# A change to a kernel

A Trainium2 kernel in Tile for eight cores. Each change is traced through the code before it is run; then its result is given, and at the end why.

## The inputs

From the reference program:

~~~python
D_MODEL = 1024
BATCH = 1
SEQ = 512
DEPTH = 2
MEM_LEN = 256
D_FF = 2816
D_CONV = 512
CONV_WIDTH = 31
D_SGU = 512
SGU_GROUPS = 4
SGU_CHUNK = 128
SGU_GROUP_DIM = D_SGU // SGU_GROUPS
NSA_HEADS = 8
NSA_KV_GROUPS = 2
NSA_HEADS_PER_GROUP = NSA_HEADS // NSA_KV_GROUPS
NSA_HEAD_DIM = 64
CMP_LEN = 32
CMP_STRIDE = 16
SEL_BLOCK = 64
TOP_N = 16
WINDOW = 512
Q_BLOCK = 128
X_HEADS = 4
X_HEAD_DIM = 128
N_BRANCHES = 3
NEG_INF = -1e30
FORCE_SCORE = 1e4
EPS = 1e-6
COLS_CONV = 2 * D_CONV
COLS_SGU = 2 * D_SGU
COLS_Q = NSA_HEADS * NSA_HEAD_DIM
COLS_KV = 3 * 2 * NSA_KV_GROUPS * NSA_HEAD_DIM
COLS_NSA_GATE = NSA_HEADS * 3
COLS_MERGE = N_BRANCHES * D_MODEL
IN_COLS = COLS_CONV + COLS_SGU + COLS_Q + COLS_KV + COLS_NSA_GATE + COLS_MERGE
SPLITS = [COLS_CONV,
          COLS_CONV + COLS_SGU,
          COLS_CONV + COLS_SGU + COLS_Q,
          COLS_CONV + COLS_SGU + COLS_Q + COLS_KV,
          COLS_CONV + COLS_SGU + COLS_Q + COLS_KV + COLS_NSA_GATE]
~~~

The reference program's inputs, by name, type and shape, before any split over the cores:

~~~text
x: bfloat16 [1, 512, 1024]
mem: bfloat16 [1, 256, 1024]
norm_ffn1: bfloat16 [2, 1024]
ffn1_wi: bfloat16 [2, 1024, 5632]
ffn1_wo: bfloat16 [2, 2816, 1024]
norm_mix: bfloat16 [2, 1024]
w_in: bfloat16 [2, 1024, 6424]
conv_w: bfloat16 [2, 31, 512]
conv_b: bfloat16 [2, 512]
conv_ln_g: bfloat16 [2, 512]
conv_ln_b: bfloat16 [2, 512]
conv_out: bfloat16 [2, 512, 1024]
sgu_norm: bfloat16 [2, 512]
sgu_ws: bfloat16 [2, 4, 128, 128]
sgu_b: bfloat16 [2, 4, 128]
sgu_out: bfloat16 [2, 512, 1024]
nsa_q_norm: bfloat16 [2, 64]
nsa_k_norm: bfloat16 [2, 3, 64]
cmp_pe: bfloat16 [2, 2, 32, 64]
cmp_w1: bfloat16 [2, 2, 2048, 64]
cmp_w2: bfloat16 [2, 2, 64, 64]
nsa_out: bfloat16 [2, 512, 1024]
w_out: bfloat16 [2, 1024, 1024]
norm_xattn: bfloat16 [2, 1024]
mem_norm: bfloat16 [2, 1024]
xq: bfloat16 [2, 1024, 512]
xkv: bfloat16 [2, 1024, 1024]
xq_norm: bfloat16 [2, 128]
xk_norm: bfloat16 [2, 128]
xo: bfloat16 [2, 512, 1024]
norm_ffn2: bfloat16 [2, 1024]
ffn2_wi: bfloat16 [2, 1024, 5632]
ffn2_wo: bfloat16 [2, 2816, 1024]
~~~

## The kernel

This version passes the check below. Parts that the changes do not touch are left out, as marked.

~~~python
import ml_dtypes
import numpy as np
import concourse.bass as bass
from concourse import mybir
from concourse.kernels.custom_comms.mesh import (
    tile_mesh_allgather_device,
    tile_mesh_alltoall_device,
)
A = mybir.ActivationFunctionType
OP = mybir.AluOpType
AX = mybir.AxisListType
BF = mybir.dt.bfloat16
# ... lines 13 to 18 stand in the diff
TH = 256
TS = 32
EPS = 1e-6
# ... lines 22 to 35 left out
def _tables():
# ... lines 37 to 45 left out
    id2 = np.concatenate([np.eye(64), np.eye(64)], 0).astype(np.float32)
# ... lines 47 to 51 left out
        rows[h, 0] = sl * 256 * (pos // 256)
        rows[h, 1] = sl * (pos % 256)
    return tab, rows
# ... lines 55 to 61 stand in the diff
    pid = nc.sync.partition_id()
    pools = {}
    import contextlib
    with contextlib.ExitStack() as st:
        def sb(name, bufs=1):
            return st.enter_context(tc.sbuf_pool(name=name, bufs=bufs))
        cp = sb("const")
        wp = sb("weights")
        stp = sb("state")
        ap = sb("act", 1)
        xp = sb("xchg", 1)
        sm = sb("small", 2)
        rq = sb("rsqrt", 1)
        ps_mm = st.enter_context(tc.psum_pool(name="ps_mm", bufs=3))
        ps_s = st.enter_context(tc.psum_pool(name="ps_s", bufs=1))
# ... lines 77 to 83 stand in the diff
            return ps_x.tile([128, 512], F32, name=name, tag="sm")
        def small16(name, dt=HF):
            return ps_x.tile([128, 1024], dt, name=name, tag="sm")
        def rsq(out, x, eps, scale=1.0):
            P, n = out.shape[0], out.shape[1]
# ... lines 89 to 99 stand in the diff
        dma(out=tab[:], in_=tab_d[:, :])
        ident, dmask, triu = tab[:, 0:128], tab[:, 128:256], tab[:, 256:384]
        cmask, id2, validb = tab[:, 384:512], tab[:, 512:576], tab[:, 576:580]
# ... lines 103 to 119 left out
        gT = [{} for _ in range(L)]
        for l in range(L):
            for key, rws, width in (("a", G1R, 128), ("b", G2R, 64)):
# ... lines 123 to 132 left out
                pt = small16(f"gps{key}{l}", BF)
# ... lines 134 to 160 left out
        def load_mid(l):
            w = {}
            win = ins["w_in"]
            wch = wp.tile([128, 8, 704], BF, name=f"wch{l}", tag="wch")
            wtk = wp.tile([128, 8, 387], BF, name=f"wtk{l}", tag="wtk")
            def cols(dst, o, off, n):
                dma(out=dst[:, :, o:o + n], in_=win[l, :, bass.ds(off, n)].rearrange("(k p) n -> p k n", p=128))
            kv = 2560
            grp = (pid // 4) * 64
            cols(wtk, 0, pid * 64 + 2048, 64)
            cols(wtk, 64, grp + kv + 2 * 128, 64)
            cols(wtk, 128, grp + kv + 4 * 128, 64)
            cols(wtk, 192, pid * 3 + 3328, 3)
            cols(wtk, 195, grp + kv + 3 * 128, 64)
# ... lines 175 to 190 stand in the diff
            dma(out=pe[:], in_=ins["cmp_pe"][l].rearrange("i l d -> (i l) d"))
            cwr = wp.tile([16, 128], BF, name=f"cwr{l}", tag="cwr")
            V.memset(cwr[:], 0.0)
            dma(out=cwr[0:15, :].rearrange("i (e c) -> i e c", e=2), in_=ins["conv_w"][l, 0:30, :].rearrange("(i e) c -> i e c", e=2))
            dma(out=cwr[15:16, 0:64], in_=ins["conv_w"][l, 30:31, :])
            wsr = wp.tile([128, 128], BF, name=f"wsr{l}", tag="wsr")
            dma(out=wsr[:], in_=ins["sgu_ws"][l, bass.ds(pid // 2, 1)].rearrange("a t s -> (a t) s"))
            sbr = wp.tile([1, 128], BF, name=f"sbr{l}", tag="sbr")
# ... lines 199 to 206 stand in the diff
            for i, nm in enumerate(("conv_out", "sgu_out", "nsa_out", "xo")):
                t_ = w3[:, i] if i < 3 else xo[:]
                for kk in range(0, 4, 2):
                    dma(out=t_[:, kk:kk + 2, :], in_=ins[nm][l, kk * 128:(kk + 2) * 128, :].rearrange("(k p) n -> p k n", p=128))
                w[nm] = t_
            wout = wp.tile([128, 8, 1024], BF, name=f"wout{l}", tag="wout")
            for kk in range(0, 8, 2):
                dma(out=wout[:, kk:kk + 2, :], in_=ins["w_out"][l, kk * 128:(kk + 2) * 128, :].rearrange("(k p) n -> p k n", p=128))
            w["w_out"] = wout
            xq = wp.tile([128, 8, 512], BF, name=f"xq{l}", tag="xq")
            for kk in range(0, 8, 4):
                dma(out=xq[:, kk:kk + 4, :], in_=ins["xq"][l, kk * 128:(kk + 4) * 128, :].rearrange("(k p) n -> p k n", p=128))
            w["xq"] = xq
        def prep_mid(l, w):
            pt = small16(f"cwps{l}", BF)
            PE.transpose(pt[:, 0:16], w["cwr"][:, :], ident[:16, :16])
            cwT = wp.tile([128, 16], F32, name=f"cwT{l}", tag="cwT")
# ... lines 224 to 230 stand in the diff
            wsT = wp.tile([128, 128], BF, name=f"wsT{l}", tag="wsT")
            V.tensor_tensor(wsT[:], pt[:, 0:128], triu, op=OP.mult)
# ... lines 233 to 244 stand in the diff
        qT = stp.tile([66, T], HF, name="qT")
        kT = [stp.tile([66, T], HF, name=f"kT{i}") for i in range(2)]
        kcT = stp.tile([66, 32], HF, name="kcT")
        V.memset(qT[64:66, :], 1.0)
        qA = stp.tile([128, T], HF, name="qA")
        kA = [stp.tile([128, T], HF, name=f"kA{i}") for i in range(2)]
        kcA = stp.tile([128, 32], HF, name="kcA")
        for i in range(2):
            dma(out=kT[i][64:66, :], in_=rows_d[bass.ds(pid, 1), :, 0:512].rearrange("a r n -> (a r) n"))
# ... lines 254 to 260 stand in the diff
        wffn[0, 1] = load_ffn(0, 1)
        for h in range(2):
            pt = small16(f"xps{h}", BF)
            for ct in range(8):
# ... lines 265 to 273 stand in the diff
                mm(p[:, 0:TS], ones_d[:], sq[:, ct, :], ct == 0, ct == 7)
            rs = sm.tile([128, TS], F32, name="rs", tag="rs")
            rsq(rs[:], p[:, 0:TS], EPS)
            def view(t_):
                return t_[:].rearrange("p (t c) -> p c t", c=8) if tok else t_[:].rearrange("p (c t) -> p c t", c=8)
# ... lines 279 to 282 left out
            V.tensor_tensor(hg[:], hg[:], bc(rs[:], 1, [128, 8, TS]), op=OP.mult)
            S.copy(view(n), hg[:])
            nl = xp.tile([128, 8 * TS], HF, name="nshl", tag=f"nshl{h}")
            V.tensor_tensor(view(nl), hg[:], view(n), op=OP.subtract)
            return n, nl
# ... lines 288 to 307 stand in the diff
                    for k in range(8):
                        for i, n_ in enumerate(na):
# ... lines 310 to 316 stand in the diff
                    V.tensor_tensor(hh[:sz, m, :], u[:sz], p[:sz, TH:2 * TH], op=OP.mult)
                else:
                    V.tensor_tensor(u[:sz], u[:sz], p[:sz, TH:2 * TH], op=OP.mult)
                    S.copy(hh[:sz, m, :], u[:sz])
                    V.tensor_tensor(hs[1][:sz, m, :], u[:sz], hh[:sz, m, :], op=OP.subtract)
            if hl:
                ys, yr = xl[h]
            else:
                ys = xp.tile([128, 8, 8, TS], HF, name="ys", tag=f"ys{h}")[:]
                yr = xp.tile([128, 8, 8 * TS], HF, name="yr", tag=f"yr{h}")[:]
            for cp_ in range(4):
                p = bank("fyp")
                for e in range(2):
                    ct = 2 * cp_ + e
                    for m, (o, sz) in enumerate(MT):
                        for i, h_ in enumerate(hs):
                            mm(p[:, e * TH:(e + 1) * TH], wo[:sz, m, ct * 128:(ct + 1) * 128], h_[:sz, m, :],
                               m == 0 and i == 0, m == 2 and i == len(hs) - 1)
                dst = ys[:, :, 2 * cp_:2 * cp_ + 2, :].rearrange("p s c t -> p c s t")
                srcp = p[:, :].rearrange("p (c s t) -> p c s t", c=2, s=8)
                if cp_ % 2 == 0:
# ... lines 338 to 344 stand in the diff
                    V.tensor_tensor(yr[:, 0:w_], yr[:, 0:w_], yr[:, w_:2 * w_], op=OP.add)
                V.scalar_tensor_tensor(hf, yr[:, 0], 0.25, hf, op0=OP.mult, op1=OP.add)
            else:
                p = small("yrp")
# ... lines 349 to 351 left out
        def mix_gates(h, na, w):
            gs = mixs[h][:, 0]
            for b in range(3):
                p = bank("gp")
                for k in range(8):
# ... lines 357 to 363 stand in the diff
            S.activation(x2[:P, 0:n], x, A.Square)
            inner = ap.tile([128, 256], F32, name="gin", tag="u", bufs=2)
            V.scalar_tensor_tensor(inner[:P, 0:n], x2[:P, 0:n], 1.0 / 0.044715, x, op0=OP.add, op1=OP.mult)
            th = x2
# ... lines 368 to 380 left out
        def mix_in(l, h, na, w):
            r = {}
            t0 = h * TH
# ... lines 384 to 387 left out
            gate = sm.tile([128, 2, 3], F32, name="gate", tag=f"gate{h}")
            vg = ap.tile([128, 2, 64], F32, name="vg", tag=f"vg{h}")
            vss = sm.tile([128, 2], F32, name="vss", tag=f"vss{h}")
            for j in range(2):
                tt = 2 * h + j
# ... lines 393 to 396 left out
                sq = ap.tile([128, 3, 64], F32, name="qsq", tag="qsq")
# ... lines 398 to 406 left out
                if tt == 0:
                    V.tensor_tensor(gate[:, j, 0:1], gate[:, j, 0:1], validb[:, 0:1], op=OP.mult)
                S.copy(vtk[:, tt].rearrange("p a d -> p (a d)"), p[:, 195:323])
                gelu2(vg[:, j, :], p[:, 323:387], 128, 64)
                vsq = ap.tile([128, 64], F32, name="vsq", tag="vsq")
# ... lines 412 to 418 stand in the diff
                pt = small("qkps")
                for j in range(2):
                    PE.transpose(pt[:64, j * 128:(j + 1) * 128], qk[:, j, i, :], id32[:])
                put_qk(dst, dA, cs, pt[:64, 0:256], gain, hl, i == 0)
            pa = bank("pa")
            for e in range(2):
# ... lines 425 to 435 stand in the diff
                    mm(pu[:64, 0:TH], w["ch"][:, k, 256:320], n_[:, :, k], k == 0 and i == 0, k == 7 and i == nn - 1)
            ug = ap.tile([64, TH], F32, name="ug", tag=f"ug{h}")
            gelu2(ug[:], pu[:64, 0:TH], 64, TH)
            r["ug"] = ug
            return r
        def mix_branch(l, h, r, w):
            g = gT[l]
            t0 = h * TH
            bs = mixs[h][0:64, 1]
            hl = l == 0
            nb, b0 = NBLK[h], BLK0[h]
            pc = small("cps")
# ... lines 448 to 454 stand in the diff
            for i in range(2):
                V.tensor_scalar(hid[:, i, 0:nb], pc[:64, i * 32:i * 32 + nb], w["peb"][:, i:i + 1], None, op0=OP.add)
                S.activation(cth[:, i, 0:nb], hid[:, i, 0:nb], A.Tanh, scale=0.5)
                V.scalar_tensor_tensor(hb[:, i, 0:nb], cth[:, i, 0:nb], 1.0, hid[:, i, 0:nb], op0=OP.add, op1=OP.mult)
            pk = small("ckp")
            for i in range(2):
                mm(pk[:nb, i * 64:(i + 1) * 64], hb[:, i, 0:nb], w["cw2"][:, i, :])
            V.tensor_scalar(vc[h][:nb, :], pk[:nb, 64:128], 0.5, None, op0=OP.mult)
# ... lines 463 to 469 left out
            pt = small("kcps")
# ... lines 471 to 473 left out
            for j in range(2):
                tt = 2 * h + j
                ln = (tt + 1) * 128
                q_ = qT[:, tt * 128:(tt + 1) * 128]
                ps = ps_s.tile([128, 2, 512], F32, name="sc", tag="sc")
# ... lines 479 to 485 left out
                if hl:
                    mm(pcs[:, 0:nbt], qA[:, tt * 128:(tt + 1) * 128], kcA[:, 0:nbt], False, False)
                mm(pcs[:, 0:nbt], ident, cmask[:, tt * 32:tt * 32 + nbt], False, True)
                nm = sm.tile([128, 3], F32, name="nm", tag="nm")
# ... lines 490 to 515 stand in the diff
                pTc = ap.tile([16, 2, 128], HF, name="pTcs", tag="pTcs", bufs=2)
                for hh_ in range(h + 1):
                    V.tensor_copy(pTc[:NBLK[hh_], hh_, :], ptc[:NBLK[hh_], hh_ * 128:(hh_ + 1) * 128])
                po = small("po")
                first = True
                for hh_ in range(h + 1):
                    mm(po[:64, 0:128], vc[hh_][:NBLK[hh_], :], pTc[:NBLK[hh_], hh_, :], first, False)
# ... lines 523 to 529 stand in the diff
                mm(pcv[:64, 0:TH], w["cdg"][:, i, :], hp[:, t0 + 2 * i:t0 + 2 * i + TH], i == 0, i == 15)
            V.tensor_scalar(bs[:, :, 0, :], pcv[:64, 0:TH].rearrange("p (s t) -> p s t", s=8), 0.5, g["conv_b"], op0=OP.mult, op1=OP.add)
            vst = sm.tile([128, 2], F32, name="vst", tag="vst")
            V.tensor_reduce(vst[:], r["vsa"][:].rearrange("p r j -> p j r"), axis=AX.X, op=OP.add)
# ... lines 534 to 536 left out
            for j in range(2):
                vn = ap.tile([128, 64], HF, name="vn", tag="vn", bufs=2)
                V.scalar_tensor_tensor(vn[:], r["vg"][:, j, :], vrs[:, j:j + 1], w["sgn"][:], op0=OP.mult, op1=OP.mult)
                mm(pm[:64, j * 128:(j + 1) * 128], vn[:], w["wsT"][:], True, False)
                mm(pm[:64, j * 128:(j + 1) * 128], ones_x[0:1, 0:64], w["sbr"][0:1, :], False, True)
            V.scalar_tensor_tensor(bs[:, :, 1, :], r["ug"][:].rearrange("p (s t) -> p s t", s=8), 0.5,
# ... lines 543 to 549 stand in the diff
            xc = br[:, :, 0, :]
# ... lines 551 to 561 stand in the diff
                mm(p2[:64, 0:TS], ones_c[0:64, 0:64], sq[:, r_, :], r_ == 0, r_ == 7)
            rs = sm.tile([64, TS], F32, name="lrs", tag="lrs")
            rsq(rs[:], p2[:64, 0:TS], EPS, 64.0)
            V.tensor_tensor(xm[:], xm[:], bc(rs[:], 1, [64, 8, TS]), op=OP.mult)
            V.tensor_tensor(xm[:], xm[:], bc(g["conv_ln_g"], 2, [64, 8, TS]), op=OP.mult)
# ... lines 567 to 580 stand in the diff
                    for k in range(4):
                        mm(p[:, ct * TS:(ct + 1) * TS], w[nm][:, k, ct * 128:(ct + 1) * 128], bx[:, b, k, :], k == 0, k == 3)
                V.scalar_tensor_tensor(ms[:, min(b, 1)], gv[:, :, b, :], 1.0, p[:, 0:8 * TS].rearrange("p (c t) -> p c t", c=8),
# ... lines 584 to 590 stand in the diff
                for k in range(8):
                    mm(p[:, ct * TS:(ct + 1) * TS], w["w_out"][:, k, ct * 128:(ct + 1) * 128], mb[:, k, :], k == 0, k == 7)
            hf = hT[h][:].rearrange("p c t -> p (c t)")
            V.scalar_tensor_tensor(hf, p[:, 0:8 * TS], 0.5, hf, op0=OP.mult, op1=OP.add)
        def xattn(l, h, w):
# ... lines 596 to 598 left out
            ns = [n_[:].rearrange("p (c t) -> p c t", c=8) for n_ in norm_shard(h, g["norm_xattn"], hl=hl) if n_ is not None]
            p = bank("xqp")
            for hd in range(4):
                for k in range(8):
# ... lines 603 to 619 stand in the diff
            s_ = small("xs")
            for hd in range(4):
                o_ = s_[hd * 32:(hd + 1) * 32, 0:256]
                c_ = slice(hd * TS, (hd + 1) * TS)
                mm(o_, qx[:, c_], KT[:, hd, :], True, not hl)
                if hl:
                    mm(o_, ql[:, c_], KT[:, hd, :], False, False)
# ... lines 627 to 649 stand in the diff
                for hd in range(4):
                    mm(py[:, ct * TS:(ct + 1) * TS], w["xo"][:, hd, ct * 128:(ct + 1) * 128], oT[:, hd * TS:(hd + 1) * TS], hd == 0, hd == 3)
            hf = hT[h][:].rearrange("p c t -> p (c t)")
            V.tensor_tensor(hf, py[:, 0:8 * TS], hf, op=OP.add)
        mem = [None, None]
# ... lines 655 to 661 stand in the diff
            memr = sc2[:, 0:2048].rearrange("p (m d) -> p m d", m=2)
# ... lines 663 to 676 stand in the diff
            for m in range(2):
                V.tensor_scalar(memn[:, m, :], memr[:, m, :], mrs[:, m:m + 1], None, op0=OP.mult)
            for c4 in range(0, 8, 2):
                pt = small("memps")
                for c in range(2):
                    for m in range(2):
                        PE.transpose(pt[:, c * 256 + m * 128:c * 256 + (m + 1) * 128], memn[:, m, (c4 + c) * 128:(c4 + c + 1) * 128], id32[:])
# ... lines 684 to 706 stand in the diff
                    rs = ap.tile([128, 256], F32, name="kmrs", tag="u", bufs=2)
                    for c in range(2):
                        rsq(rs[:, c * 128:(c + 1) * 128], p2[:, c * 128:(c + 1) * 128], 128 * EPS, 64.0)
                    V.scalar_tensor_tensor(rs[:], src, gT[l]["xqk"][:, 1:2], rs[:], op0=OP.mult, op1=OP.mult)
# ... lines 711 to 713 left out
                for m in range(2):
                    pt = small("vmps")
# ... lines 716 to 719 left out
        lo_t = wp.tile([128, 2, 8, 8 * TS], HF, name="nlo", tag="wi", bufs=2)
        na = [ag_norm(h, gT[0]["norm_ffn1"], lo=lo_t) for h in range(2)]
        xs3 = wp.tile([128, 6, 2048], BF, name="xscr3", tag="w3")
        xs1 = wp.tile([128, 2, 2048], BF, name="xscr1", tag="xo")
# ... lines 724 to 772 stand in the diff
~~~

## The check

Each version is built for the chip and then run in the instruction-level simulator with its race detector on. The run must end, and the outputs must be finite and agree with the reference within bounds. A version can fail by a data race, a semaphore race, a deadlock, NaN or inf, wrong values, a read of memory that it has not written, or a refusal by the build. The simulator fills memory that was never written with NaN and refuses most reads of bytes that still belong to an earlier tile. Tile gives a tile its slot at its first write; tiles of one tag take their slots in the order in which the code first writes them, while other ready work may be reordered; a deadlock over slots is found when the kernel is built.

## Change 1, to the kernel above

~~~diff
--- before.py
+++ after.py
@@ -13,6 +13,10 @@
 HF = mybir.dt.float16
 F32 = mybir.dt.float32
 I32 = mybir.dt.int32
+RS_M = 1.5856994809035072e9
+RS_A = -3.320374383509904
+RS_B = 4.953648754356055
+RS_S = 6.934214796974336
 RG = [list(range(8))]
 L = 2
 T = 512
@@ -55,7 +59,14 @@
 def kernel(tc, ins, outs):
     nc = tc.nc
     V, S, PE, G = nc.vector, nc.scalar, nc.tensor, nc.gpsimd
-    dma = nc.sync.dma_start
+    gate = [None]
+    def dma(out, in_):
+        i_ = nc.sync.dma_start(out=out, in_=in_)
+        if gate[0] is not None:
+            tc.add_manual_dep(i_.ins, gate[0].ins.name,
+                              mybir.DependencyInfo(mybir.DependencyClass.Sync, mybir.DependencyReason.DATA),
+                              reason="weight loads yield to the first exchange")
+        return i_
     tab_np, rows_np = _tables()
     tab_d = nc.inline_tensor(tab_np.astype(ml_dtypes.bfloat16), name="tabs")
     rows_d = nc.inline_tensor(rows_np.astype(np.float16), name="alibi_rows")
@@ -77,7 +88,7 @@
         ps_t = st.enter_context(tc.psum_pool(name="ps_t", bufs=1))
         ps_x = st.enter_context(tc.psum_pool(name="ps_x", bufs=2))
         def mm(out, lhsT, rhs, start=True, stop=True):
-            PE.matmul(out, lhsT=lhsT, rhs=rhs, start=start, stop=stop)
+            return PE.matmul(out, lhsT=lhsT, rhs=rhs, start=start, stop=stop)
         def bank(name):
             return ps_mm.tile([128, 512], F32, name=name, tag="mm")
         def small(name, dt=F32):
@@ -89,11 +100,13 @@
             xe = rq.tile([128, n], F32, name="rqx", tag=f"rqx{n}")[:P]
             t_ = rq.tile([128, n], F32, name="rqt", tag=f"rqt{n}")[:P]
             V.tensor_scalar(xe, x, scale, eps, op0=OP.mult, op1=OP.add)
-            V.tensor_scalar(out.bitcast(I32), xe.bitcast(I32), -0.5, float(0x5F3759DF), op0=OP.mult, op1=OP.add)
-            for _ in range(2):
-                V.scalar_tensor_tensor(t_, out, -0.5, out, op0=OP.mult, op1=OP.mult)
-                V.tensor_tensor(t_, t_, xe, op=OP.mult)
-                V.scalar_tensor_tensor(out, t_, 1.5, out, op0=OP.add, op1=OP.mult)
+            V.tensor_scalar(out.bitcast(I32), xe.bitcast(I32), -0.5, RS_M, op0=OP.mult, op1=OP.add)
+            V.scalar_tensor_tensor(t_, out, RS_S, out, op0=OP.mult, op1=OP.mult)
+            V.tensor_tensor(t_, t_, xe, op=OP.mult)
+            V.scalar_tensor_tensor(t_, t_, RS_A, t_, op0=OP.add, op1=OP.mult)
+            V.scalar_tensor_tensor(out, t_, RS_B, out, op0=OP.add, op1=OP.mult)
+        def ST(h):
+            return h
         def bc(ap_, axis, shape):
             return ap_.unsqueeze(axis).to_broadcast(shape)
         tab = cp.tile([128, 4 * 128 + 64 + 4], BF, name="tab")
@@ -175,16 +188,13 @@
             cols(wtk, 259, grp + kv + 5 * 128, 64)
             cols(wtk, 323, pid * 64 + 1536, 64)
             cols(wch, 0, grp + kv, 64)
-            cols(wch, 64, pid * 64, 64)
-            cols(wch, 128, grp + kv + 128, 64)
+            cols(wch, 64, grp + kv + 128, 64)
+            cols(wch, 128, pid * 64, 64)
             cols(wch, 192, pid * 64 + 512, 64)
             cols(wch, 256, pid * 64 + 1024, 64)
             for b in range(3):
                 cols(wch, 320 + b * 128, pid * 128 + 3352 + b * 1024, 128)
             w["ch"], w["tk"] = wch, wtk
-            cw1 = wp.tile([64, 2, 32, 64], BF, name=f"cw1_{l}", tag="cw1")
-            for i in range(2):
-                dma(out=cw1[:, i], in_=ins["cmp_w1"][l, i].rearrange("(l d) j -> d l j", d=64))
             cw2 = wp.tile([64, 2, 64], BF, name=f"cw2_{l}", tag="cw2")
             dma(out=cw2[:], in_=ins["cmp_w2"][l].rearrange("i j d -> j i d"))
             pe = wp.tile([64, 64], BF, name=f"pe{l}", tag="pe")
@@ -199,8 +209,13 @@
             dma(out=sbr[:], in_=ins["sgu_b"][l, bass.ds(pid // 2, 1), :])
             sgn = wp.tile([128, 64], BF, name=f"sgn{l}", tag="sgn")
             dma(out=sgn[:], in_=ins["sgu_norm"][l:l + 1, :].to_broadcast([128, 64]))
-            w.update(cw1=cw1, cw2=cw2, pe=pe, cwr=cwr, wsr=wsr, sbr=sbr, sgn=sgn)
+            w.update(cw2=cw2, pe=pe, cwr=cwr, wsr=wsr, sbr=sbr, sgn=sgn)
             return w
+        def load_cw1(l, w):
+            cw1 = wp.tile([128, 32, 64], BF, name=f"cw1_{l}", tag="cw1")
+            for i in range(2):
+                dma(out=cw1[i * 64:(i + 1) * 64], in_=ins["cmp_w1"][l, i].rearrange("(l d) j -> d l j", d=64))
+            w["cw1"] = cw1
         def load_mid_b(l, w):
             w3 = wp.tile([128, 3, 4, 1024], BF, name=f"w3_{l}", tag="w3")
             xo = wp.tile([128, 4, 1024], BF, name=f"xo{l}", tag="xo")
@@ -224,7 +239,7 @@
             V.tensor_copy(cwT[:], pt[:, 0:16])
             cdg = wp.tile([128, 16, 64], BF, name=f"cdg{l}", tag="cdg")
             for i in range(16):
-                G.tensor_scalar(cdg[:, i, :], id2, cwT[:, i:i + 1], None, op0=OP.mult)
+                V.tensor_scalar(cdg[:, i, :], id2, cwT[:, i:i + 1], None, op0=OP.mult)
             w["cdg"] = cdg
             pt = small16(f"wsps{l}", BF)
             PE.transpose(pt[:, 0:128], w["wsr"][:, :], ident)
@@ -233,12 +248,13 @@
             w["wsT"] = wsT
             pt = small16(f"peps{l}", BF)
             PE.transpose(pt[:64, 0:64], w["pe"][:, :], ident[:64, :64])
-            peT = wp.tile([64, 64], BF, name=f"peT{l}", tag="peT")
-            V.tensor_copy(peT[:], pt[:64, 0:64])
+            peT = wp.tile([128, 32], BF, name=f"peT{l}", tag="peT")
+            for i in range(2):
+                V.tensor_copy(peT[i * 64:(i + 1) * 64], pt[:64, i * 32:(i + 1) * 32])
             pb = small(f"pebps{l}")
             for i in range(2):
                 for q in range(32):
-                    mm(pb[:64, i:i + 1], w["cw1"][:, i, q, :], peT[:, i * 32 + q:i * 32 + q + 1], q == 0, q == 31)
+                    mm(pb[:64, i:i + 1], w["cw1"][i * 64:(i + 1) * 64, q, :], peT[i * 64:(i + 1) * 64, q:q + 1], q == 0, q == 31)
             peb = wp.tile([64, 2], F32, name=f"peb{l}", tag="peb")
             V.tensor_copy(peb[:], pb[:64, 0:2])
             w["peb"] = peb
@@ -254,7 +270,7 @@
         dma(out=kcT[64:66, :], in_=rows_d[bass.ds(pid, 1), :, 512:544].rearrange("a r n -> (a r) n"))
         hp = stp.tile([128, 544], HF, name="hp")
         V.memset(hp[:], 0.0)
-        kvc = stp.tile([64, 2, T], HF, name="kvc")
+        kvc = stp.tile([128, T], HF, name="kvc")
         vtk = stp.tile([128, 4, 2, 64], HF, name="vtk")
         vc = [stp.tile([16, 64], HF, name=f"vc{h}") for h in range(2)]
         wffn = {}
@@ -265,9 +281,9 @@
                 PE.transpose(pt[:, ct * TS:(ct + 1) * TS], xin[h][:, ct * 128:(ct + 1) * 128], ident[:TS, :TS])
             V.tensor_copy(hT[h][:].rearrange("p c t -> p (c t)"), pt[:, 0:8 * TS])
         def norm_shard(h, g, tok=False, hl=False):
-            sq = ap.tile([128, 8, TS], HF, name="sq", tag="sq")
+            sq = ap.tile([128, 8, TS], HF, name="sq", tag=f"sq{h}")
             S.activation(sq[:], hT[h][:], A.Square, scale=0.125)
-            hg = ap.tile([128, 8, TS], F32, name="hg", tag="hg")
+            hg = ap.tile([128, 8, TS], F32, name="hg", tag=f"hg{h}")
             V.tensor_tensor(hg[:], hT[h][:], bc(g, 2, [128, 8, TS]), op=OP.mult)
             p = small("nps")
             for ct in range(8):
@@ -288,20 +304,21 @@
         def ag_norm(h, g, tok=False, lo=None):
             n, nl = norm_shard(h, g, tok, lo is not None)
             na = xp.tile([128, 8, 8 * TS], HF, name="nall", tag=f"nall{h}")
-            tile_mesh_allgather_device(tc, na[:], n[:], "R P F -> S P R F", replica_groups=RG)
+            tile_mesh_allgather_device(tc, na[:], n[:], "R P F -> S P R F", replica_groups=RG, stream=ST(h))
             res = [na[:]]
             if lo is not None:
-                tile_mesh_allgather_device(tc, lo[:, h], nl[:], "R P F -> S P R F", replica_groups=RG)
+                tile_mesh_allgather_device(tc, lo[:, h], nl[:], "R P F -> S P R F", replica_groups=RG, stream=ST(h))
                 res.append(lo[:, h])
             if tok:
                 return [r.rearrange("p r (t c) -> p (r t) c", c=8) for r in res]
             return [r.rearrange("p r (c t) -> p r c t", c=8) for r in res]
+        first = []
         def ffn(h, na, wi, wo, xl=None):
             hl = xl is not None
             hh = ap.tile([128, 3, TH], HF, name="hh", tag=f"hh{h}")
             hs = [hh]
             if hl:
-                hs.append(ap.tile([128, 3, TH], HF, name="hhl", tag="pr", bufs=2))
+                hs.append(xp.tile([128, 3, TH], HF, name="hhl", tag=f"ys{h}"))
             for m, (o, sz) in enumerate(MT):
                 p = bank("ffp")
                 for half in range(2):
@@ -310,7 +327,8 @@
                             mm(p[:sz, half * TH:(half + 1) * TH], wi[:, k, half * 352 + o:half * 352 + o + sz],
                                n_[:, :, k, :], k == 0 and i == 0, k == 7 and i == len(na) - 1)
                 th = ap.tile([128, TH], F32, name="th", tag="th", bufs=2)
-                S.activation(th[:sz], p[:sz, 0:TH], A.Tanh, scale=0.5)
+                i_ = S.activation(th[:sz], p[:sz, 0:TH], A.Tanh, scale=0.5)
+                first.append(i_)
                 u = ap.tile([128, TH], F32, name="u", tag="u", bufs=2)
                 V.scalar_tensor_tensor(u[:sz], th[:sz], 1.0, p[:sz, 0:TH], op0=OP.add, op1=OP.mult)
                 if not hl:
@@ -338,7 +356,7 @@
                     S.copy(dst, srcp)
                 else:
                     V.tensor_copy(dst, srcp)
-            tile_mesh_alltoall_device(tc, yr, ys.rearrange("p s c t -> p s (c t)"), replica_groups=RG)
+            tile_mesh_alltoall_device(tc, yr, ys.rearrange("p s c t -> p s (c t)"), replica_groups=RG, stream=ST(h))
             hf = hT[h][:].rearrange("p c t -> p (c t)")
             if hl:
                 for w_ in (4, 2, 1):
@@ -357,7 +375,7 @@
                     mm(p[:, 0:TH], w["ch"][:, k, 320 + b * 128:448 + b * 128], na[0][:, :, k], k == 0, k == 7)
                 S.activation(gs[:, :, b, :], p[:, 0:TH].rearrange("p (s t) -> p s t", s=8), A.Tanh, scale=0.5)
             gr = mixr[h][:, 0]
-            tile_mesh_alltoall_device(tc, gr, gs.rearrange("p s b t -> p s (b t)"), replica_groups=RG)
+            tile_mesh_alltoall_device(tc, gr, gs.rearrange("p s b t -> p s (b t)"), replica_groups=RG, stream=ST(h))
             return gr
         def gelu2(out, x, P, n):
             x2 = ap.tile([128, 256], F32, name="gx2", tag="th", bufs=2)
@@ -412,7 +430,7 @@
                 S.activation(vsq[:], vg[:, j, :], A.Square, accum_out=vss[:, j:j + 1])
             r["gate"] = gate
             vsa = xp.tile([128, 8, 2], F32, name="vsa", tag=f"vsa{h}")
-            tile_mesh_allgather_device(tc, vsa[:], vss[:], "R P F -> S P R F", replica_groups=RG)
+            tile_mesh_allgather_device(tc, vsa[:], vss[:], "R P F -> S P R F", replica_groups=RG, stream=ST(h))
             r["vg"], r["vsa"] = vg, vsa
             cs = slice(t0, t0 + TH)
             for i, (dst, dA, gain) in enumerate(((qT, qA, g["nsa_q_norm"]), (kT[0], kA[0], g["kg8"][:, 1:2]), (kT[1], kA[1], g["kg8"][:, 2:3]))):
@@ -425,11 +443,11 @@
                 for k in range(8):
                     for i, n_ in enumerate(na):
                         mm(pa[:, e * TH:(e + 1) * TH], w["ch"][:, k, e * 128:(e + 1) * 128], n_[:, :, k], k == 0 and i == 0, k == 7 and i == nn - 1)
-            S.copy(kvc[:, :, t0:t0 + TH], pa[0:64, :].rearrange("p (e t) -> p e t", e=2))
+            S.copy(kvc[:, t0:t0 + TH], pa[:, 0:TH])
             th = ap.tile([128, TH], F32, name="cth", tag="u", bufs=2)
-            S.activation(th[64:128], pa[64:128, TH:2 * TH], A.Tanh, scale=0.5)
-            V.scalar_tensor_tensor(hp[0:64, 30 + t0:30 + t0 + TH], th[64:128], 1.0, pa[64:128, 0:TH], op0=OP.add, op1=OP.mult)
-            V.scalar_tensor_tensor(hp[64:128, 29 + t0:29 + t0 + TH], th[64:128], 1.0, pa[64:128, 0:TH], op0=OP.add, op1=OP.mult)
+            S.activation(th[0:64], pa[64:128, TH:2 * TH], A.Tanh, scale=0.5)
+            V.scalar_tensor_tensor(hp[0:64, 30 + t0:30 + t0 + TH], th[0:64], 1.0, pa[0:64, TH:2 * TH], op0=OP.add, op1=OP.mult)
+            V.scalar_tensor_tensor(hp[64:128, 29 + t0:29 + t0 + TH], th[0:64], 1.0, pa[0:64, TH:2 * TH], op0=OP.add, op1=OP.mult)
             pu = bank("pu")
             for k in range(8):
                 for i, n_ in enumerate(na):
@@ -448,7 +466,7 @@
             for i in range(2):
                 for q in range(32):
                     st_ = 16 * b0 + q
-                    mm(pc[:64, i * 32:i * 32 + nb], w["cw1"][:, i, q, :], kvc[:, i, st_:st_ + 16 * (nb - 1) + 1:16], q == 0, q == 31)
+                    mm(pc[:64, i * 32:i * 32 + nb], w["cw1"][i * 64:(i + 1) * 64, q, :], kvc[i * 64:(i + 1) * 64, st_:st_ + 16 * (nb - 1) + 1:16], q == 0, q == 31)
             hid = sm.tile([64, 2, 16], F32, name="hid", tag="hid")
             cth = sm.tile([64, 2, 16], F32, name="cmt", tag="cmt")
             hb = sm.tile([64, 2, 16], HF, name="hb", tag="hb")
@@ -490,26 +508,26 @@
                 V.tensor_reduce(nm[:, 1:3], ps[:, :, 0:ln], axis=AX.X, op=OP.max, negate=True)
                 V.tensor_reduce(nm[:, 0:1], pcs[:, 0:nbt], axis=AX.X, op=OP.max, negate=True)
                 su = sm.tile([128, 3], F32, name="su", tag="su")
-                pr = ap.tile([128, 2, 512], HF, name="pr", tag="pr", bufs=2)
+                pr = [ap.tile([128, 512], HF, name="pr", tag="pr", bufs=3) for _ in range(2)]
                 prc = ap.tile([128, 32], HF, name="prc", tag="prc", bufs=2)
                 S.activation(prc[:, 0:nbt], pcs[:, 0:nbt], A.Exp, bias=nm[:, 0:1], accum_out=su[:, 0:1])
                 for i in range(2):
-                    S.activation(pr[:, i, 0:ln], ps[:, i, 0:ln], A.Exp, bias=nm[:, 1 + i:2 + i], accum_out=su[:, 1 + i:2 + i])
+                    S.activation(pr[i][:, 0:ln], ps[:, i, 0:ln], A.Exp, bias=nm[:, 1 + i:2 + i], accum_out=su[:, 1 + i:2 + i])
                 ws = sm.tile([128, 3], F32, name="ws", tag="ws")
                 V.reciprocal(ws[:], su[:])
                 V.tensor_tensor(ws[:], ws[:], r["gate"][:, j, :], op=OP.mult)
                 dg = ap.tile([128, 3, 128], HF, name="dg", tag="dg", bufs=2)
                 for i in range(3):
                     V.tensor_scalar(dg[:, i, :], ident, ws[:, i:i + 1], None, op0=OP.mult)
-                pTs = ap.tile([128, 2, 512], HF, name="pTs", tag="pTs", bufs=2)
+                pTs = [ap.tile([128, 512], HF, name="pTs", tag="pTs", bufs=3) for _ in range(2)]
                 for i in range(2):
                     pt2 = ps_t.tile([128, 512], F32, name="pT", tag="pT")
                     for s_ in range(tt + 1):
-                        mm(pt2[:, s_ * 128:(s_ + 1) * 128], pr[:, i, s_ * 128:(s_ + 1) * 128], dg[:, 1 + i, :])
+                        mm(pt2[:, s_ * 128:(s_ + 1) * 128], pr[i][:, s_ * 128:(s_ + 1) * 128], dg[:, 1 + i, :])
                     if i == 0:
-                        V.tensor_copy(pTs[:, i, 0:ln], pt2[:, 0:ln])
+                        V.tensor_copy(pTs[i][:, 0:ln], pt2[:, 0:ln])
                     else:
-                        S.copy(pTs[:, i, 0:ln], pt2[:, 0:ln])
+                        S.copy(pTs[i][:, 0:ln], pt2[:, 0:ln])
                 ptc = small("pTc")
                 for hh_ in range(h + 1):
                     mm(ptc[:NBLK[hh_], hh_ * 128:(hh_ + 1) * 128], prc[:, BLK0[hh_]:BLK0[hh_] + NBLK[hh_]], dg[:, 0, :])
@@ -523,7 +541,7 @@
                     first = False
                 for i in range(2):
                     for s_ in range(tt + 1):
-                        mm(po[:64, 0:128], vtk[:, s_, i, :], pTs[:, i, s_ * 128:(s_ + 1) * 128], False, i == 1 and s_ == tt)
+                        mm(po[:64, 0:128], vtk[:, s_, i, :], pTs[i][:, s_ * 128:(s_ + 1) * 128], False, i == 1 and s_ == tt)
                 S.copy(bs[:, 4 * j:4 * j + 4, 2, :], po[:64, 0:128].rearrange("p (s t) -> p s t", s=4))
             pcv = bank("pcv")
             for i in range(16):
@@ -543,7 +561,7 @@
                                    pm[:64, 0:TH].rearrange("p (s t) -> p s t", s=8), op0=OP.mult, op1=OP.mult)
             br = mixr[h][0:64, 1].rearrange("p r (b t) -> p r b t", b=3)
             tile_mesh_alltoall_device(tc, mixr[h][0:64, 1], bs.rearrange("p s b t -> p s (b t)"),
-                                      replica_groups=RG)
+                                      replica_groups=RG, stream=ST(h))
             return br
         def mix_out(l, h, br, gr, w):
             g = gT[l]
@@ -551,11 +569,11 @@
             p = small("lnp")
             for r_ in range(8):
                 mm(p[:64, 0:TS], ones_c[0:64, 0:64], br[:, r_, 0, :], r_ == 0, r_ == 7)
-            xm = ap.tile([64, 8, TS], F32, name="xm", tag="hg")
+            xm = ap.tile([64, 8, TS], F32, name="xm", tag=f"hg{h}")
             mu = sm.tile([64, TS], F32, name="mu", tag="mu")
             V.tensor_copy(mu[:], p[:64, 0:TS])
             V.tensor_tensor(xm[:], xc, bc(mu[:], 1, [64, 8, TS]), op=OP.subtract)
-            sq = ap.tile([64, 8, TS], HF, name="lsq", tag="sq")
+            sq = ap.tile([64, 8, TS], HF, name="lsq", tag=f"sq{h}")
             S.activation(sq[:], xm[:], A.Square, scale=0.125)
             p2 = small("lnp2")
             for r_ in range(8):
@@ -567,14 +585,14 @@
             V.tensor_tensor(xm[:], xm[:], bc(g["conv_ln_b"], 2, [64, 8, TS]), op=OP.add)
             th = ap.tile([64, 8, TS], F32, name="lth", tag="th", bufs=2)
             S.activation(th[:], xm[:], A.Tanh, scale=0.5)
-            bx = ap.tile([128, 3, 4, TS], HF, name="bx", tag="bx")
+            bx = ap.tile([128, 3, 4, TS], HF, name="bx", tag=f"bx{h}")
             for e in range(2):
                 V.scalar_tensor_tensor(bx[e * 64:(e + 1) * 64, 0], th[:, e::2, :], 1.0, xm[:, e::2, :], op0=OP.add, op1=OP.mult)
                 for b in range(1, 3):
                     eng = S.copy if e == 0 else V.tensor_copy
                     eng(bx[e * 64:(e + 1) * 64, b], br[:, e::2, b, :])
             gv = gr.rearrange("p c (b t) -> p c b t", b=3)
-            ms = ap.tile([128, 2, 8, TS], F32, name="ms", tag="ms")
+            ms = ap.tile([128, 2, 8, TS], F32, name="ms", tag=f"ms{h}")
             for b, nm in enumerate(("conv_out", "sgu_out", "nsa_out")):
                 p = bank("yp")
                 for ct in range(8):
@@ -584,7 +602,7 @@
                                        op0=OP.add, op1=OP.mult)
                 if b == 1:
                     V.scalar_tensor_tensor(ms[:, 0], ms[:, 0], 0.5, ms[:, 1], op0=OP.mult, op1=OP.add)
-            mb = ap.tile([128, 8, TS], HF, name="mb", tag="mb")
+            mb = ap.tile([128, 8, TS], HF, name="mb", tag=f"mb{h}")
             V.tensor_tensor(mb[:], ms[:, 0], ms[:, 1], op=OP.add)
             p = bank("wop")
             for ct in range(8):
@@ -603,17 +621,17 @@
                     for i, n_ in enumerate(ns):
                         mm(p[:, hd * TS:(hd + 1) * TS], w["xq"][:, k, hd * 128:(hd + 1) * 128], n_[:, k, :],
                            k == 0 and i == 0, k == 7 and i == len(ns) - 1)
-            sq = ap.tile([128, 128], HF, name="xsq", tag="xsq")
+            sq = ap.tile([128, 128], HF, name="xsq", tag=f"xsq{h}")
             S.activation(sq[:], p[:, 0:128], A.Square, scale=0.125)
             p2 = small("xn")
             mm(p2[:, 0:128], ones_x[:], sq[:])
             rs = sm.tile([128, 128], F32, name="xrs", tag="xrs")
             rsq(rs[:], p2[:, 0:128], 128 * EPS, 64.0)
-            qx = ap.tile([128, 128], HF, name="qx", tag="qx")
+            qx = ap.tile([128, 128], HF, name="qx", tag=f"qx{h}")
             if hl:
                 V.scalar_tensor_tensor(rs[:], p[:, 0:128], g["xqk"][:, 0:1], rs[:], op0=OP.mult, op1=OP.mult)
                 S.copy(qx[:], rs[:])
-                ql = ap.tile([128, 128], HF, name="ql", tag="ql")
+                ql = ap.tile([128, 128], HF, name="ql", tag=f"ql{h}")
                 V.tensor_tensor(ql[:], rs[:], qx[:], op=OP.subtract)
             else:
                 V.scalar_tensor_tensor(qx[:], p[:, 0:128], g["xqk"][:, 0:1], rs[:], op0=OP.mult, op1=OP.mult)
@@ -627,23 +645,23 @@
                     mm(o_, qx[:, c_], KL[:, hd, :], False, True)
             nm = sm.tile([128, 1], F32, name="xnm", tag="xnm")
             V.tensor_reduce(nm[:], s_[:, 0:256], axis=AX.X, op=OP.max, negate=True)
-            pr = ap.tile([128, 256], HF, name="xpr", tag="xpr")
+            pr = ap.tile([128, 256], HF, name="xpr", tag=f"xpr{h}")
             su = sm.tile([128, 1], F32, name="xsu", tag="xsu")
             S.activation(pr[:], s_[:, 0:256], A.Exp, bias=nm[:], accum_out=su[:])
             ri = sm.tile([128, 1], F32, name="xri", tag="xri")
             V.reciprocal(ri[:], su[:])
-            dg = ap.tile([128, 128], HF, name="xdg", tag="xdg")
+            dg = ap.tile([128, 128], HF, name="xdg", tag=f"xdg{h}")
             V.tensor_scalar(dg[:], ident, ri[:], None, op0=OP.mult)
             pt = small("xpt")
             for m in range(2):
                 mm(pt[:, m * 128:(m + 1) * 128], pr[:, m * 128:(m + 1) * 128], dg[:])
-            pT = ap.tile([128, 256], HF, name="xpT", tag="xpT")
+            pT = ap.tile([128, 256], HF, name="xpT", tag=f"xpT{h}")
             V.tensor_copy(pT[:], pt[:, 0:256])
             po = small("xo")
             for hd in range(4):
                 for m in range(2):
                     mm(po[:, hd * TS:(hd + 1) * TS], VM[:, m, hd, :], pT[:, m * 128 + hd * TS:m * 128 + (hd + 1) * TS], m == 0, m == 1)
-            oT = ap.tile([128, 128], HF, name="xoT", tag="xoT")
+            oT = ap.tile([128, 128], HF, name="xoT", tag=f"xoT{h}")
             V.tensor_copy(oT[:], po[:, 0:128])
             py = bank("xyp")
             for ct in range(8):
@@ -655,7 +673,7 @@
         def mem_prep():
             sc = wp.tile([128, 8, 1024], BF, name="memscr", tag="wout")
             sc2 = wp.tile([128, 4096], BF, name="memscr2", tag="xq")
-            sc3 = wp.tile([128, 4096], BF, name="memscr3", tag="cw1")
+            sc3 = wp.tile([128, 2048], BF, name="memscr3", tag="cw1")
             memn = sc[:, 0:4].rearrange("p a n -> p (a n)").bitcast(F32).rearrange("p (m d) -> p m d", m=2)
             kva = sc[:, 0:4].rearrange("p a n -> p (a n)").bitcast(F32).rearrange("p (r m) -> p r m", r=8)
             mT = sc[:, 4:8].rearrange("p a n -> p (a n)").bitcast(F32).rearrange("p (c m) -> p c m", c=8)
@@ -663,14 +681,12 @@
             mlo = sc2[:, 0:2048].bitcast(HF).rearrange("p (c m) -> p c m", c=8)
             mhi = sc2[:, 2048:4096].bitcast(HF).rearrange("p (c m) -> p c m", c=8)
             xkvs = [sc3[:, 1024 * l:1024 * (l + 1)].rearrange("p (k n) -> p k n", k=8) for l in range(L)]
-            kvs = sc3[:, 2048:2560].bitcast(F32)
-            mf = sc3[:, 2560:3072].bitcast(F32)
             dma(out=memr, in_=ins["mem"][0].rearrange("(m p) d -> p m d", p=128))
             for l in range(L):
                 dma(out=xkvs[l], in_=ins["xkv"][l].rearrange("(k p) n -> p k n", p=128))
             mss = sm.tile([128, 2], F32, name="mss", tag="mss")
             for m in range(2):
-                sq = ap.tile([128, 1024], BF, name="memsq", tag="pTs", bufs=2)
+                sq = xp.tile([128, 1024], BF, name="memsq", tag=f"yr{m}")
                 S.activation(sq[:], memr[:, m, :], A.Square, accum_out=mss[:, m:m + 1])
             mrs = sm.tile([128, 2], F32, name="mrs", tag="mrs")
             rsq(mrs[:], mss[:], EPS, 1.0 / 1024)
@@ -684,23 +700,24 @@
                 S.copy(mT[:, c4:c4 + 2, :].rearrange("p c m -> p (c m)"), pt[:, 0:512])
             for l in range(L):
                 for c in range(8):
-                    G.tensor_scalar(mf, mT[:, c, :], gT[l]["mem_norm"][:, c:c + 1], None, op0=OP.mult)
-                    G.tensor_copy(mhi[:, c, :], mf)
+                    gm = gT[l]["mem_norm"][:, c:c + 1]
+                    S.activation(mhi[:, c, :], mT[:, c, :], A.Copy, scale=gm)
                     if l == 0:
-                        G.tensor_tensor(mlo[:, c, :], mf, mhi[:, c, :], op=OP.subtract)
+                        V.scalar_tensor_tensor(mlo[:, c, :], mT[:, c, :], gm, mhi[:, c, :], op0=OP.mult, op1=OP.subtract)
                 p = small("kvp")
                 mm_ = [mhi, mlo] if l == 0 else [mhi]
                 for k in range(8):
                     for i, m_ in enumerate(mm_):
                         mm(p[:, 0:256], xkvs[l][:, k, :], m_[:, k, :], k == 0 and i == 0, k == 7 and i == len(mm_) - 1)
-                S.copy(kvs, p[:, 0:256])
-                tile_mesh_allgather_device(tc, kva, kvs, "R P F -> S P R F", replica_groups=RG)
+                kvs = ap.tile([128, 256], F32, name="kvs", tag="th", bufs=2)
+                S.copy(kvs[:], p[:, 0:256])
+                tile_mesh_allgather_device(tc, kva, kvs[:], "R P F -> S P R F", replica_groups=RG, stream=None)
                 KT = stp.tile([128, 4, 256], HF, name=f"KT{l}")
                 KL = stp.tile([128, 4, 256], HF, name=f"KL{l}") if l == 0 else None
                 VM = stp.tile([128, 2, 4, 128], HF, name=f"VM{l}")
                 for hd in range(4):
                     src = kva[:, hd, :]
-                    sq = ap.tile([128, 256], HF, name="kmsq", tag="pTs", bufs=2)
+                    sq = ap.tile([128, 256], HF, name="kmsq", tag="pTs", bufs=3)
                     S.activation(sq[:], src, A.Square, scale=0.125)
                     p2 = small("kmn")
                     mm(p2[:, 0:256], ones_x[:], sq[:])
@@ -724,49 +741,70 @@
         fl = [xs3[:, 0:2], xs3[:, 2:4], xs3[:, 4:6], xs1[:]]
         fl = [f.rearrange("p a n -> p (a n)").bitcast(F32) for f in fl]
         xl = [(fl[2 * h].rearrange("p (s c t) -> p s c t", s=8, c=8), fl[2 * h + 1].rearrange("p (s n) -> p s n", s=8)) for h in range(2)]
-        mem_prep()
-        wm = load_mid(0)
-        for l in range(L):
-            if l > 0:
-                na = [ag_norm(h, gT[l]["norm_ffn1"]) for h in range(2)]
-            for h in range(2):
-                ffn(h, na[h], *wffn[l, 1], xl=xl if l == 0 else None)
+        wm = [None, None]
+        rr, gr, br, mixs, mixr = [None] * 2, [None] * 2, [None] * 2, [None] * 2, [None] * 2
+        def f1(l, h):
+            ffn(h, na[h], *wffn[l, 1], xl=xl if l == 0 else None)
+            if (l, h) == (0, 0):
+                gate[0] = first[0]
+                wm[0] = load_mid(0)
+            na[h] = ag_norm(h, gT[l]["norm_mix"], True, lo=lo_t if l == 0 else None)
+        def m1(l, h):
+            mixs[h] = xp.tile([128, 2, 8, 3, TS], HF, name="mixs", tag=f"ys{h}")
+            mixr[h] = xp.tile([128, 2, 8, 3 * TS], HF, name="mixr", tag=f"yr{h}")
+            rr[h] = mix_in(l, h, na[h], wm[l])
+            gr[h] = mix_gates(h, na[h], wm[l])
+        def m2(l, h):
+            br[h] = mix_branch(l, h, rr[h], wm[l])
+        def m3(l, h):
+            mix_out(l, h, br[h], gr[h], wm[l])
+            xattn(l, h, wm[l])
+            na[h] = ag_norm(h, gT[l]["norm_ffn2"])
+        def f2(l, h):
+            ffn(h, na[h], *wffn[l, 2])
             if l == 0:
-                load_mid_b(0, wm)
-            prep_mid(l, wm)
-            na = [ag_norm(h, gT[l]["norm_mix"], True, lo=lo_t if l == 0 else None) for h in range(2)]
-            mixs = [xp.tile([128, 2, 8, 3, TS], HF, name="mixs", tag=f"ys{h}") for h in range(2)]
-            mixr = [xp.tile([128, 2, 8, 3 * TS], HF, name="mixr", tag=f"yr{h}") for h in range(2)]
-            rr = [None, None]
-            gr = [None, None]
-            br = [None, None]
-            for h in range(2):
-                rr[h] = mix_in(l, h, na[h], wm)
-                gr[h] = mix_gates(h, na[h], wm)
-            if l == 0:
+                na[h] = ag_norm(h, gT[1]["norm_ffn1"])
+            else:
+                final(h)
+        def hook(name, l):
+            if (name, l) == ("f1", 0):
+                load_mid_b(0, wm[0])
                 wffn[0, 2] = load_ffn(0, 2)
+            elif (name, l) == ("m1", 0):
                 wffn[1, 1] = load_ffn(1, 1)
-            for h in range(2):
-                br[h] = mix_branch(l, h, rr[h], wm)
-            for h in range(2):
-                mix_out(l, h, br[h], gr[h], wm)
-                xattn(l, h, wm)
-            if l == 0:
-                wm = load_mid(1)
-                load_mid_b(1, wm)
-            na = [ag_norm(h, gT[l]["norm_ffn2"]) for h in range(2)]
-            for h in range(2):
-                ffn(h, na[h], *wffn[l, 2])
-            if l == 0:
+            elif (name, l) == ("m2", 0):
+                wm[1] = load_mid(1)
+                load_cw1(1, wm[1])
+            elif (name, l) == ("m3", 0):
+                load_mid_b(1, wm[1])
+            elif (name, l) == ("f2", 0):
+                prep_mid(1, wm[1])
                 wffn[1, 2] = load_ffn(1, 2)
-        for h in range(2):
-            hb = ap.tile([128, 8, TS], BF, name="hbf", tag="sq")
+        def final(h):
+            hb = ap.tile([128, 8, TS], BF, name="hbf", tag=f"sq{h}")
             V.tensor_copy(hb[:], hT[h][:])
             oo = xp.tile([TS, 1024], BF, name="oo", tag=f"nall{h}")
             pt = small16("ops", BF)
             for ct in range(8):
                 PE.transpose(pt[:TS, ct * 128:(ct + 1) * 128], hb[:, ct, :], ident)
-            V.tensor_copy(oo[:], pt[:TS, :])
+            S.copy(oo[:], pt[:TS, :])
             oa = wp.tile([TS, 8, 1024], BF, name="oa", tag=("wout", "w3")[h])
-            tile_mesh_allgather_device(tc, oa[:], oo[:], "R P F -> S P R F", replica_groups=RG)
+            tile_mesh_allgather_device(tc, oa[:], oo[:], "R P F -> S P R F", replica_groups=RG, stream=ST(h))
             dma(out=outs[0][0, h * TH:(h + 1) * TH, :].rearrange("(r p) d -> p r d", p=TS), in_=oa[:])
+        seq = [(nm, f, l) for l in range(L) for nm, f in (("f1", f1), ("m1", m1), ("m2", m2), ("m3", m3), ("f2", f2))]
+        LAG = 1
+        for i in range(len(seq) + LAG):
+            if i < len(seq):
+                nm, f, l = seq[i]
+                if (nm, l) == ("m3", 0):
+                    pass
+                f(l, 0)
+            if i >= LAG:
+                nm, f, l = seq[i - LAG]
+                f(l, 1)
+                hook(nm, l)
+            if i == 0:
+                mem_prep()
+                load_cw1(0, wm[0])
+                gate[0] = None
+                prep_mid(0, wm[0])
~~~

### Trace

1. Hunks in order.
   - RS_* constants and a new `rsq`: one cubic step replaces two Newton steps.
   - `dma` becomes a wrapper with an optional gate. `mm` returns its instruction. `ST(h)` gives a stream to each collective outside mem_prep.
   - `wch` columns 64..191 are swapped. `cw1` goes from [64,2,32,64] to [128,32,64], with i on partitions, loaded by `load_cw1`.
   - `cdg` is built on V instead of G. `peT` becomes [128,32] and `pb` uses partition halves. `kvc` becomes [128,T].
   - Tags sq, hg, bx, ms, mb and the xattn tags become per h. `hhl` moves to `ys{h}`, `memsq` to `yr{m}`, `kvs` to `th`.
   - The `pa` consumers and the `pc` matmuls are re-indexed. `pr` and `pTs` are split, bufs=3.
   - mem_prep works on S and V instead of G. The main loop becomes a lagged pipeline.

2. Is `rsq` still a reciprocal root? The magic falls from 1597463007 to 1585699481, which is 11763526 / 2^23 = 1.40 binades, so the seed is about 2.64 times too small. Then y²x is about 0.143, and t = 6.934·0.143 is about 1. The factor is t(t−3.320)+4.954 = 2.63, which restores the scale. In-place `t_` has the same start and step as its input. The values close; the remaining relative error is small, and the bound is not printed.

3. Does the column swap stay consistent? e=0 covers wch 0:128, which is compressed k on partitions 0-63 and v on 64-127; `S.copy(kvc[:, t0:t0 + TH], pa[:, 0:TH])` keeps that. e=1 covers 128:256, conv value on 0-63 and its gate on 64-127. `S.activation(th[0:64], pa[64:128, TH:2 * TH]...)` reads the gate, and both `hp` writes read `pa[0:64, TH:2 * TH]`. One PSUM tensor per V instruction. Closed.

4. Space: the per-h duplicates add 512+1024+768+2048+512 for sq, hg, bx, ms, mb, and 256+256+256+512+256+512+256 for xattn: 7168 bytes. Removed: cw1 4096, kvc 1024, pr 1024 (4096 to 3072), pTs 1024, peT 64: 7232. Net −64 bytes per partition among these tags. Closed.

5. The gate: `gate[0] = first[0]` is the first Tanh of ffn(0,0). That Tanh needs `wffn[0, 1]`, whose load was issued with gate None. The gated loads (load_mid(0), mem_prep, load_cw1) come after it, so no cycle forms. The local `gate` in mix_in and the local `first` in mix_branch shadow the lists only in their own functions.

6. The pipeline, by trips.
   - i=0: f1(0,0), mem_prep, load_cw1, prep_mid(0). `memscr3` (cw1, 2048 elements, 4096 bytes) precedes cw1_0.
   - i=1: m1(0,0), f1(0,1), then load_mid_b(0), which takes w3 and xo after the last xl use.
   - i=2: m2(0,0) precedes m1(0,1). Does m2(0,0) read h=1 data? With 15 blocks, assuming BLK0 0 (the constants are left out), the last window is tokens 224..255. Conv tap i=15 reads hp column 285, whose lower half would be token 256. `V.memset(hp[:], 0.0)` wrote it, and cwr[15, 64:] is zero. Closed.
   - i=5: f1(1,0), f2(0,1), prep_mid(1). Layer 0's cdg and wsT were last read in m2(0,1) at i=3.
   `lo[:, 0]` is rewritten by f1(0,0)'s gather while f1(0,1) reads only `lo[:, 1]`; these are disjoint bytes.

7. Last trips: at i=9, f2(1,0) calls final(0), whose `oa` has tag "wout", before m3(1,1) reads `w["w_out"]` in the code. Is this a slot deadlock? `oa` waits for wout1's readers, the last being mix_out(1,1). That one needs br[1], exchanged in m2(1,1) at i=8, plus gr, th, hg1 and PSUM. PSUM tile `ops` is freed by `S.copy(oo[:]...)`, which does not need `oa`. So mix_out(1,1) is free to run first, and no cycle shows in the printed lines. What streams share inside the collective library is left out, so nothing is concluded from it.

8. mem_prep: `S.activation(mhi[:, c, :], mT[:, c, :], A.Copy, scale=gm)` takes a per-partition scale, which the ScalarE form provides. `mlo` is mT·gm − mhi, the residual as before. `memsq` on yr0/yr1 precedes mixr in code, and ffn with xl does not use yr. Closed.

9. The re-packed compression matmuls. `mm(pb[:64, i:i + 1], w["cw1"][i * 64:(i + 1) * 64, q, :], peT[i * 64:(i + 1) * 64, q:q + 1], q == 0, q == 31)`. Contraction K=64. For i=0 the operands start at partition 0, which is row tile 0; for i=1 they start at 64, which is row tile 64. Start partitions agree within each matmul, so the operands are legal.
   Output: both i write `pb[:64]`, columns 0 and 1, of one `small` tile, hence one 2 KiB bank and quadrants 0 and 1.
   Order: i=0 q=0..31 is 32 matmuls in row tile 0, then i=1 q=0..31 in row tile 64. The boundary pair is i=0 q=31 and i=1 q=0, both TensorE writes into one bank. Does anything hold the second until the first has written? No instruction on another engine lies between. The Trainium skill's TensorE page says that matmuls in different row tiles run concurrently in the array, starting about 4 ns apart. In-order completion gives no gap between their write streams.

10. Is concurrent writing harmless, the columns being disjoint? The Trainium skill's PSUM page says that different row tiles may not access the same bank at the same time, that software must synchronise them, and that two such writes into one bank × quadrant raise a collision or silently give wrong sums at 1 or 2 columns. `pb` writes 1 column each. Tile leaves a same-engine TensorE pair to queue order, which does not cover row tiles.
    The removed form had `w["cw1"][:, i, q, :]` on partitions 0-63 for both i, a single row tile, so the hazard is new.

11. The same pattern recurs in mix_branch: `mm(pc[:64, i * 32:i * 32 + nb], w["cw1"][i * 64:(i + 1) * 64, q, :], kvc[i * 64:(i + 1) * 64, ...])`. There nb is 15 or so, columns 0..14 and 32..46 of one `cps` tile, with row tiles 0 and 64 back to back at the boundary. It happens once per h and layer. As for has_written, group 1 starts only after group 0 is finished in issue order, in other columns, so its clear drops no partial sum. Only the concurrent bank access remains.

12. Weighing: arithmetic, column mapping, slots and space close. The unclosed place is the pair of row tiles writing one PSUM bank, first in prep_mid(0) with `pb`, then in every `pc`. Nothing in the printed code orders the boundary pair. The forecast is a PSUM bank conflict reported as a race; the doubt is whether the simulator models row-tile concurrency.

Verdict before the run: it fails with a data race (chance of passing: 39 in 100).

### Result

The version failed with a data race.

~~~text
concourse.bass_interp.WorkerRaceCondition: Worker process crashed during simulation: 1 (exit code 1), 2 (exit code 1), 3 (exit code 1), 4 (exit code 1), 5 (exit code 1), 6 (exit code 1), 7 (exit code 1), 8 (exit code 1)
Worker 1 raised bass_rust.PsumBankConflict: PSUM bank conflict (core 0): PE WRITE(pebps0_954) and the earlier PE WRITE(pebps0_954) both use PSUM bank 7, partitions 0-31, and nothing orders them: the earlier instruction is PE instruction #670 and engine PE is only synchronized with PE instructions through #606. PSUM collision: two Tensor Engine matmuls from different row tiles (stationary operands at SBUF partitions 0 and 64, tiling mode 64x64) write the same PSUM bank quadrant (partitions 0-63 and 0-63) without ordering. The PE array runs different row tiles of one tiling mode concurrently; on [cut]
Prior Instruction I-986 :  PE Matmult out=[dt.float32@pebps0_954_set:[[512, 64], [1, 1]]] in=[dt.bfloat16@peT0_951_set+31:[[32, 64], [1, 1]], dt.bfloat16@cw1_0_921_set+1984:[[2048, 64], [1, 64]]] start_tensor_calc=False stop_tensor_calc=True tile_size=(64, 64) tile_position=(0, 0) ldweights=False  layer=timed_kernel
Current Instruction I-987 :  PE Matmult wait:S[DVE_88]>=225 out=[dt.float32@pebps0_954_set+1:[[512, 64], [1, 1]]] in=[dt.bfloat16@peT0_951_set+2048:[[32, 64], [1, 1]], dt.bfloat16@cw1_0_921_set+131072:[[2048, 64], [1, 64]]] start_tensor_calc=True stop_tensor_calc=False tile_size=(64, 64) tile_position=(64, 0) ldweights=False  layer=timed_kernel
Prior Instruction Traceback:
File "kernel.py", line 810, in kernel
prep_mid(0, wm[0])
File "kernel.py", line 257, in prep_mid
mm(pb[:64, i:i + 1], w["cw1"][i * 64:(i + 1) * 64, q, :], peT[i * 64:(i + 1) * 64, q:q + 1], q == 0, q == 31)
File "kernel.py", line 91, in mm
return PE.matmul(out, lhsT=l
~~~

## Trying a fix

Steps 9 and 10 found it: PE I-986 (tile position (0, 0)) and I-987 ((64, 0)) both write `pebps0_954` in bank 7 unordered, PE being synchronized only through #606. Step 11 names the twin, `cps`. The collision text is cut. Each `i` needs its own PSUM bank.

~~~diff
--- before.py
+++ after.py
@@ -252,10 +252,11 @@
             for i in range(2):
                 V.tensor_copy(peT[i * 64:(i + 1) * 64], pt[:64, i * 32:(i + 1) * 32])
-            pb = small(f"pebps{l}")
+            pb = [small(f"pebps{l}") for _ in range(2)]
             for i in range(2):
                 for q in range(32):
-                    mm(pb[:64, i:i + 1], w["cw1"][i * 64:(i + 1) * 64, q, :], peT[i * 64:(i + 1) * 64, q:q + 1], q == 0, q == 31)
+                    mm(pb[i][:64, 0:1], w["cw1"][i * 64:(i + 1) * 64, q, :], peT[i * 64:(i + 1) * 64, q:q + 1], q == 0, q == 31)
             peb = wp.tile([64, 2], F32, name=f"peb{l}", tag="peb")
-            V.tensor_copy(peb[:], pb[:64, 0:2])
+            for i in range(2):
+                V.tensor_copy(peb[:, i:i + 1], pb[i][:64, 0:1])
             w["peb"] = peb
         qT = stp.tile([66, T], HF, name="qT")
@@ -463,14 +464,14 @@
             hl = l == 0
             nb, b0 = NBLK[h], BLK0[h]
-            pc = small("cps")
+            pc = [small("cps") for _ in range(2)]
             for i in range(2):
                 for q in range(32):
                     st_ = 16 * b0 + q
-                    mm(pc[:64, i * 32:i * 32 + nb], w["cw1"][i * 64:(i + 1) * 64, q, :], kvc[i * 64:(i + 1) * 64, st_:st_ + 16 * (nb - 1) + 1:16], q == 0, q == 31)
+                    mm(pc[i][:64, 0:nb], w["cw1"][i * 64:(i + 1) * 64, q, :], kvc[i * 64:(i + 1) * 64, st_:st_ + 16 * (nb - 1) + 1:16], q == 0, q == 31)
             hid = sm.tile([64, 2, 16], F32, name="hid", tag="hid")
             cth = sm.tile([64, 2, 16], F32, name="cmt", tag="cmt")
             hb = sm.tile([64, 2, 16], HF, name="hb", tag="hb")
             for i in range(2):
-                V.tensor_scalar(hid[:, i, 0:nb], pc[:64, i * 32:i * 32 + nb], w["peb"][:, i:i + 1], None, op0=OP.add)
+                V.tensor_scalar(hid[:, i, 0:nb], pc[i][:64, 0:nb], w["peb"][:, i:i + 1], None, op0=OP.add)
                 S.activation(cth[:, i, 0:nb], hid[:, i, 0:nb], A.Tanh, scale=0.5)
                 V.scalar_tensor_tensor(hb[:, i, 0:nb], cth[:, i, 0:nb], 1.0, hid[:, i, 0:nb], op0=OP.add, op1=OP.mult)
~~~

Two live tiles of tag `sm` take the two banks of `ps_x`, so the row tiles write different banks; a later tenant waits for the VectorE read of the earlier one. No PSUM is added. Each pair needs both slots at once, and `ckp` can follow once the first `cps` is read, so no slot cycle shows. The first crash came early: a later fault in the lagged loop, its streams or the root's accuracy may have been hidden. Chance of passing: 66 in 100.

The patched version passed the check.

The run confirms that, with the `pb` and `pc` hunks together, the version builds, ends and agrees with the reference; it was not run on a chip. Neither hunk was tested alone, so the need for the `pc` hunk rests on the code. The patch cures the fault and keeps the stacked `cw1`. It gives up slack in PSUM: each pair can hold both `sm` slots. It does not need both at once, as said before the run: Tile gives a slot at the first write, and the VectorE read of the first tile needs nothing from the second, so the second could wait for that read. No further place shows in the printed lines.

## Why change 1 failed

The rule that decides the case is in the Trainium skill's PSUM page: different row tiles of one tiling mode may not write one bank × quadrant at the same time, and software must order them. Before the change `w["cw1"][:, i, q, :]` kept both groups on partitions 0-63, in one row tile, where queue order was enough. A chip can be harmed too: if the two writes overlap, the result is, by that page, an error or, at 1-2 columns, silently wrong sums.

The trace in hindsight. Steps 9 and 10 decided it, and they hold. Step 11's `pc` pair was not reached in the failing run; the patched version separates it as well.

Recounts hold: step 2's 11763526 / 2^23 is 1.40, and step 4's sums are 7168 and 7232 bytes. Step 6 assumed BLK0, and step 7 left the streams and the collective library open; the patched version's pass, with those lines unchanged, shows no fault there in the simulator. The doubt in step 12, whether the simulator models row-tile concurrency, is settled: it does.

To carry over. When a change moves matmul operands to another start partition, work out each matmul's row tile and check that matmuls from different row tiles of one tiling mode never write one PSUM bank × quadrant unless something beyond queue order orders them. Disjoint columns do not help; a PSUM tile for each row tile is one way to meet the rule.
